# Reordering the opening loads on the sync queue in `joint_attention`

A Trainium2 kernel in raw Bass, reviewed for correctness before it was run.

## The reference

~~~python
import math
import jax, jax.numpy as jnp
from jax import lax
import numpy as np
D_MODEL = 1024
BATCH = 1
SEQ = 1024
DEPTH = 2
DEC_BATCH = 8
DEC_SEQ = 16
PAST_LEN = 2048
CHUNK = 64
HEAD_DIM = 64
ROPE_THETA = 10000.0
NORM_EPS = 1e-6
Q_BLOCK = 128
NEG_INF = -1e30
SCALE = HEAD_DIM ** -0.5
A_Q_HEADS = 8
A_KV_HEADS = 2
A_GROUP = A_Q_HEADS // A_KV_HEADS
WINDOW = 128
WINDOW_CHUNKS = WINDOW // CHUNK
B_HEADS = 4
C_HEADS = 16
FORGET_BIAS_CENTER = 4.0
D_FF = -(-(8 * D_MODEL) // (3 * 256)) * 256
N_EVEN = (DEPTH + 1) // 2
N_ODD = DEPTH // 2
A_Q_W = A_Q_HEADS * HEAD_DIM
A_KV_W = A_KV_HEADS * HEAD_DIM
B_QK_W = 2 * B_HEADS * HEAD_DIM
B_V_W = B_HEADS * 2 * HEAD_DIM
AB_IN = A_Q_W + 2 * A_KV_W + 2 * B_QK_W + B_V_W
AB_OUT = A_Q_W + B_V_W
AB_SPLITS = (A_Q_W, A_Q_W + A_KV_W, A_Q_W + 2 * A_KV_W, A_Q_W + 2 * A_KV_W + B_QK_W, A_Q_W + 2 * A_KV_W + 2 * B_QK_W)
C_W = C_HEADS * HEAD_DIM
C_IN = 3 * C_W + C_HEADS
kernel_name = 'hybrid_streaming_encoder_step'
def _rmsnorm(x, g):
    x32 = x.astype(jnp.float32)
    y = x32 * lax.rsqrt(jnp.mean(x32 * x32, axis=-1, keepdims=True) + NORM_EPS)
    return (y * g.astype(jnp.float32)).astype(x.dtype)
def _rope(x, pos):
    half = HEAD_DIM // 2
    inv_freq = ROPE_THETA ** (-jnp.arange(half, dtype=jnp.float32) / half)
    ang = pos.astype(jnp.float32)[:, None] * inv_freq[None, :]
    cos = jnp.cos(ang)[:, None, :]
    sin = jnp.sin(ang)[:, None, :]
    x32 = x.astype(jnp.float32)
    x1, x2 = x32[..., :half], x32[..., half:]
    return jnp.concatenate([x1 * cos - x2 * sin, x2 * cos + x1 * sin], axis=-1).astype(x.dtype)
def _to_blocks(a):
    b, t = a.shape[:2]
    return jnp.moveaxis(a.reshape((b, t // Q_BLOCK, Q_BLOCK) + a.shape[2:]), 1, 0)
def _from_blocks(a):
    a = jnp.moveaxis(a, 0, 1)
    return a.reshape((a.shape[0], a.shape[1] * a.shape[2]) + a.shape[3:])
def _lambda_init(layer):
    return 0.8 - 0.6 * math.exp(-0.3 * layer)
def _softmax_with_sink(scores, sink):
    s = jnp.broadcast_to(sink.astype(jnp.float32)[:, :, None, None], scores.shape[:-1] + (1,))
    p = jax.nn.softmax(jnp.concatenate([scores, s], axis=-1), axis=-1)
    return p[..., :-1]
def _window_attend_prompt(q, k, v, sink):
    b, t = q.shape[:2]
    n_c = t // CHUNK
    n_s = (WINDOW_CHUNKS + 1) * CHUNK
    qc = q.reshape(b, n_c, CHUNK, A_KV_HEADS, A_GROUP, HEAD_DIM)
    def band(a):
        ac = a.reshape(b, n_c, CHUNK, A_KV_HEADS, HEAD_DIM)
        ap = jnp.pad(ac, ((0, 0), (WINDOW_CHUNKS, 0), (0, 0), (0, 0), (0, 0)))
        return jnp.concatenate([ap[:, j:j + n_c] for j in range(WINDOW_CHUNKS + 1)], axis=2)
    kb, vb = band(k), band(v)
    kpos = (jnp.arange(n_c)[:, None] - WINDOW_CHUNKS) * CHUNK + jnp.arange(n_s)[None, :]
    valid = (kpos >= 0)[None, :, None, None, None, :]
    scores = jnp.einsum('bcqkgd,bcskd->bckgqs', qc, kb).astype(jnp.float32) * SCALE
    scores = jnp.where(valid, scores, NEG_INF)
    p = _softmax_with_sink(scores, sink.reshape(A_KV_HEADS, A_GROUP))
    out = jnp.einsum('bckgqs,bcskd->bcqkgd', p.astype(v.dtype), vb)
    return out.reshape(b, t, A_Q_HEADS, HEAD_DIM)
def _window_attend_general(q, k, v, qpos, kpos, sink):
    b, tq = q.shape[:2]
    qg = q.reshape(b, tq, A_KV_HEADS, A_GROUP, HEAD_DIM)
    scores = jnp.einsum('btkgd,bskd->bkgts', qg, k).astype(jnp.float32) * SCALE
    qc = (qpos // CHUNK)[:, None]
    kc = (kpos // CHUNK)[None, :]
    mask = (kc <= qc) & (kc >= qc - WINDOW_CHUNKS)
    scores = jnp.where(mask, scores, NEG_INF)
    p = _softmax_with_sink(scores, sink.reshape(A_KV_HEADS, A_GROUP))
    out = jnp.einsum('bkgts,bskd->btkgd', p.astype(v.dtype), v)
    return out.reshape(b, tq, A_Q_HEADS, HEAD_DIM)
def _diff_lambda(b_lambda, lam_init):
    l = b_lambda.astype(jnp.float32)
    return jnp.exp(jnp.sum(l[0] * l[1])) - jnp.exp(jnp.sum(l[2] * l[3])) + lam_init
def _diff_attend(q, k, v, qpos, kpos, lam):
    b, tq = q.shape[:2]
    tk = k.shape[1]
    q2 = q.reshape(b, tq, B_HEADS, 2, HEAD_DIM)
    k2 = k.reshape(b, tk, B_HEADS, 2, HEAD_DIM)
    scores = jnp.einsum('bthed,bshed->bhets', q2, k2).astype(jnp.float32) * SCALE
    mask = (kpos // CHUNK)[None, :] <= (qpos // CHUNK)[:, None]
    p = jax.nn.softmax(jnp.where(mask, scores, NEG_INF), axis=-1)
    attn = p[:, :, 0] - lam * p[:, :, 1]
    return jnp.einsum('bhts,bshd->bthd', attn.astype(v.dtype), v)
def _fox_attend(q, k, v, cq, ck, qpos, kpos):
    scores = jnp.einsum('bthd,bshd->bhts', q, k).astype(jnp.float32) * SCALE
    scores = scores + jnp.moveaxis(cq, 1, 2)[..., :, None] - jnp.moveaxis(ck, 1, 2)[..., None, :]
    mask = kpos[None, :] <= qpos[:, None]
    p = jax.nn.softmax(jnp.where(mask, scores, NEG_INF), axis=-1)
    return jnp.einsum('bhts,bshd->bthd', p.astype(v.dtype), v)
def _ab_project(h, w_in, pos):
    b, t, _ = h.shape
    qa, ka, va, qb, kb, vb = jnp.split(h @ w_in, AB_SPLITS, axis=-1)
    qa = _rope(qa.reshape(b, t, A_Q_HEADS, HEAD_DIM), pos)
    ka = _rope(ka.reshape(b, t, A_KV_HEADS, HEAD_DIM), pos)
    va = va.reshape(b, t, A_KV_HEADS, HEAD_DIM)
    qb = _rope(qb.reshape(b, t, 2 * B_HEADS, HEAD_DIM), pos)
    kb = _rope(kb.reshape(b, t, 2 * B_HEADS, HEAD_DIM), pos)
    vb = vb.reshape(b, t, B_HEADS, 2 * HEAD_DIM)
    return qa, ka, va, qb, kb, vb
def _ab_merge(oa, ob, w_sub, lam_init, w_out):
    b, t = oa.shape[:2]
    ob = _rmsnorm(ob, w_sub) * (1.0 - lam_init)
    cat = jnp.concatenate([oa.reshape(b, t, A_Q_W), ob.reshape(b, t, B_V_W)], axis=-1)
    return cat @ w_out
def _mixer_ab_prompt(h, pos, w_in, w_out, sink, b_lambda, w_sub, lam_init):
    qa, ka, va, qb, kb, vb = _ab_project(h, w_in, pos)
    oa = _window_attend_prompt(qa, ka, va, sink)
    lam = _diff_lambda(b_lambda, lam_init)
    ob = _from_blocks(lax.map(lambda blk: _diff_attend(blk[0], kb, vb, blk[1], pos, lam),
                              (_to_blocks(qb), pos.reshape(-1, Q_BLOCK))))
    win = min(WINDOW, h.shape[1])
    return _ab_merge(oa, ob, w_sub, lam_init, w_out), (ka[:, -win:], va[:, -win:], kb, vb)
def _mixer_ab_sample(h, pos, c_ak, c_av, c_bk, c_bv, w_in, w_out, sink, b_lambda, w_sub, lam_init):
    qa, ka, va, qb, kb, vb = _ab_project(h, w_in, pos)
    past = c_bk.shape[1]
    win = c_ak.shape[1]
    ak_all = jnp.concatenate([c_ak, ka], axis=1)
    av_all = jnp.concatenate([c_av, va], axis=1)
    apos = jnp.concatenate([past - win + jnp.arange(win, dtype=jnp.int32), pos])
    oa = _window_attend_general(qa, ak_all, av_all, pos, apos, sink)
    lam = _diff_lambda(b_lambda, lam_init)
    bk_all = jnp.concatenate([c_bk, kb], axis=1)
    bv_all = jnp.concatenate([c_bv, vb], axis=1)
    bpos = jnp.concatenate([jnp.arange(past, dtype=jnp.int32), pos])
    ob = _diff_attend(qb, bk_all, bv_all, pos, bpos, lam)
    return _ab_merge(oa, ob, w_sub, lam_init, w_out), (ak_all[:, -win:], av_all[:, -win:], kb, vb)
def _c_project(h, w_in, b_f):
    b, t, _ = h.shape
    q, k, v, f = jnp.split(h @ w_in, (C_W, 2 * C_W, 3 * C_W), axis=-1)
    q = q.reshape(b, t, C_HEADS, HEAD_DIM)
    k = k.reshape(b, t, C_HEADS, HEAD_DIM)
    v = v.reshape(b, t, C_HEADS, HEAD_DIM)
    logf = jax.nn.log_sigmoid(f.astype(jnp.float32) + b_f.astype(jnp.float32))
    return q, k, v, logf
def _mixer_c_prompt(h, pos, w_in, b_f, w_out):
    b, t, _ = h.shape
    q, k, v, logf = _c_project(h, w_in, b_f)
    c = jnp.cumsum(logf, axis=1)
    o = _from_blocks(lax.map(lambda blk: _fox_attend(blk[0], k, v, blk[1], c, blk[2], pos),
                             (_to_blocks(q), _to_blocks(c), pos.reshape(-1, Q_BLOCK))))
    return o.reshape(b, t, C_W) @ w_out, (k, v, logf)
def _mixer_c_sample(h, pos, c_k, c_v, c_logf, w_in, b_f, w_out):
    b, t, _ = h.shape
    past = c_k.shape[1]
    q, k, v, logf = _c_project(h, w_in, b_f)
    logf_all = jnp.concatenate([c_logf.astype(jnp.float32), logf], axis=1)
    c_all = jnp.cumsum(logf_all, axis=1)
    k_all = jnp.concatenate([c_k, k], axis=1)
    v_all = jnp.concatenate([c_v, v], axis=1)
    kpos = jnp.concatenate([jnp.arange(past, dtype=jnp.int32), pos])
    o = _fox_attend(q, k_all, v_all, c_all[:, past:], c_all, pos, kpos)
    return o.reshape(b, t, C_W) @ w_out, (k, v, logf)
def _swiglu(h, w_in, w_out):
    gate, up = jnp.split(h @ w_in, 2, axis=-1)
    return (jax.nn.silu(gate) * up) @ w_out
def setup_inputs(seed: int = 0) -> dict:
    key = jax.random.key(seed)
    ks = jax.random.split(key, 20)
    def nrm(k, shape, scale=1.0):
        return jax.random.normal(k, shape, jnp.float32) * scale
    win = min(WINDOW, PAST_LEN)
    return {
        'x_prompt': nrm(ks[0], (BATCH, SEQ, D_MODEL)),
        'x_sample': nrm(ks[1], (DEC_BATCH, DEC_SEQ, D_MODEL)),
        'cache_a_k': nrm(ks[2], (N_EVEN, DEC_BATCH, win, A_KV_HEADS, HEAD_DIM)),
        'cache_a_v': nrm(ks[3], (N_EVEN, DEC_BATCH, win, A_KV_HEADS, HEAD_DIM)),
        'cache_b_k': nrm(ks[4], (N_EVEN, DEC_BATCH, PAST_LEN, 2 * B_HEADS, HEAD_DIM)),
        'cache_b_v': nrm(ks[5], (N_EVEN, DEC_BATCH, PAST_LEN, B_HEADS, 2 * HEAD_DIM)),
        'cache_c_k': nrm(ks[6], (N_ODD, DEC_BATCH, PAST_LEN, C_HEADS, HEAD_DIM)),
        'cache_c_v': nrm(ks[7], (N_ODD, DEC_BATCH, PAST_LEN, C_HEADS, HEAD_DIM)),
        'cache_c_logf': jax.nn.log_sigmoid(FORGET_BIAS_CENTER + nrm(ks[8], (N_ODD, DEC_BATCH, PAST_LEN, C_HEADS))),
        'norm_gains': 1.0 + nrm(ks[9], (DEPTH, 4, D_MODEL), 0.02),
        'w_ab_in': nrm(ks[10], (N_EVEN, D_MODEL, AB_IN), D_MODEL ** -0.5),
        'w_ab_out': nrm(ks[11], (N_EVEN, AB_OUT, D_MODEL), AB_OUT ** -0.5),
        'a_sinks': nrm(ks[12], (N_EVEN, A_Q_HEADS), 0.5),
        'b_lambda': nrm(ks[13], (N_EVEN, 4, HEAD_DIM), 0.1),
        'b_subln': 1.0 + nrm(ks[14], (N_EVEN, 2 * HEAD_DIM), 0.02),
        'w_c_in': nrm(ks[15], (N_ODD, D_MODEL, C_IN), D_MODEL ** -0.5),
        'c_forget_bias': FORGET_BIAS_CENTER + nrm(ks[16], (N_ODD, C_HEADS), 0.1),
        'w_c_out': nrm(ks[17], (N_ODD, C_W, D_MODEL), C_W ** -0.5),
        'w_ffn_in': nrm(ks[18], (DEPTH, D_MODEL, 2 * D_FF), D_MODEL ** -0.5),
        'w_ffn_out': nrm(ks[19], (DEPTH, D_FF, D_MODEL), D_FF ** -0.5),
    }
def reference(x_prompt, x_sample, cache_a_k, cache_a_v, cache_b_k, cache_b_v, cache_c_k, cache_c_v,
              cache_c_logf, norm_gains, w_ab_in, w_ab_out, a_sinks, b_lambda, b_subln, w_c_in,
              c_forget_bias, w_c_out, w_ffn_in, w_ffn_out):
    t_p = x_prompt.shape[1]
    t_s = x_sample.shape[1]
    past = cache_b_k.shape[2]
    pos_p = jnp.arange(t_p, dtype=jnp.int32)
    pos_s = past + jnp.arange(t_s, dtype=jnp.int32)
    yp, ys = x_prompt, x_sample
    ap_k, ap_v, bp_k, bp_v, cp_k, cp_v, cp_f = [], [], [], [], [], [], []
    as_k, as_v, bs_k, bs_v, cs_k, cs_v, cs_f = [], [], [], [], [], [], []
    for layer in range(DEPTH):
        g = norm_gains[layer]
        if layer % 2 == 0:
            e = layer // 2
            prm = (w_ab_in[e], w_ab_out[e], a_sinks[e], b_lambda[e], b_subln[e], _lambda_init(layer))
            mp, (ak, av, bk, bv) = _mixer_ab_prompt(_rmsnorm(yp, g[0]), pos_p, *prm)
            ms, (sak, sav, sbk, sbv) = _mixer_ab_sample(_rmsnorm(ys, g[0]), pos_s, cache_a_k[e], cache_a_v[e],
                                                        cache_b_k[e], cache_b_v[e], *prm)
            ap_k.append(ak); ap_v.append(av); bp_k.append(bk); bp_v.append(bv)
            as_k.append(sak); as_v.append(sav); bs_k.append(sbk); bs_v.append(sbv)
        else:
            o = layer // 2
            mp, (ck, cv, cf) = _mixer_c_prompt(_rmsnorm(yp, g[0]), pos_p, w_c_in[o], c_forget_bias[o], w_c_out[o])
            ms, (sck, scv, scf) = _mixer_c_sample(_rmsnorm(ys, g[0]), pos_s, cache_c_k[o], cache_c_v[o],
                                                  cache_c_logf[o], w_c_in[o], c_forget_bias[o], w_c_out[o])
            cp_k.append(ck); cp_v.append(cv); cp_f.append(cf)
            cs_k.append(sck); cs_v.append(scv); cs_f.append(scf)
        yp = yp + _rmsnorm(mp, g[1])
        ys = ys + _rmsnorm(ms, g[1])
        yp = yp + _rmsnorm(_swiglu(_rmsnorm(yp, g[2]), w_ffn_in[layer], w_ffn_out[layer]), g[3])
        ys = ys + _rmsnorm(_swiglu(_rmsnorm(ys, g[2]), w_ffn_in[layer], w_ffn_out[layer]), g[3])
    return (yp, ys,
            jnp.stack(ap_k), jnp.stack(ap_v), jnp.stack(bp_k), jnp.stack(bp_v),
            jnp.stack(cp_k), jnp.stack(cp_v), jnp.stack(cp_f),
            jnp.stack(as_k), jnp.stack(as_v), jnp.stack(bs_k), jnp.stack(bs_v),
            jnp.stack(cs_k), jnp.stack(cs_v), jnp.stack(cs_f))
_drawn_inputs = setup_inputs
def setup_inputs(seed=0):
    import zlib
    import numpy as np
    out = dict(_drawn_inputs(seed))
    spreads = {}
    factors = {'a_sinks': 8.0, 'b_lambda': 3.737, 'b_subln': 2.94}
    for name, (base, spread) in spreads.items():
        noise = np.random.default_rng([zlib.crc32(name.encode()), seed]).standard_normal(out[name].shape)
        drawn = base * np.exp(spread * noise) if base else spread * noise
        out[name] = __import__('jax').numpy.asarray(drawn.astype(out[name].dtype))
    for name, factor in factors.items():
        out[name] = (out[name] * factor).astype(out[name].dtype)
    return out
~~~

## The kernel before

This version passed the check below.

Parts that the change does not touch are left out, as marked.

~~~python
import math
from contextlib import ExitStack, contextmanager
import numpy as np
import concourse.bass as bass
from concourse import mybir
F32 = mybir.dt.float32
F32R = mybir.dt.float32r
BF16 = mybir.dt.bfloat16
ALU = mybir.AluOpType
ACT = mybir.ActivationFunctionType
AX = mybir.AxisListType
P = 128
D = 1024
KT = D // P
PROMPT = 1024
TILES_P = PROMPT // P
TILES = TILES_P + 1
TOKENS = TILES * P
STREAMS, FRAMES, PAST = 8, 16, 2048
DH = 64
HALF = DH // 2
CHUNK = 64
SCALE = DH ** -0.5
EPS = 1e-6
NEG = -1e30
A_Q, A_KV, B_H, C_H = 8, 2, 4, 16
A_GROUP = A_Q // A_KV
AB_IN = A_Q * DH + 2 * A_KV * DH + 3 * 2 * B_H * DH
C_IN = 3 * D + C_H
D_FF = 2816
WIN = 128
LAM_INIT = 0.8 - 0.6 * math.exp(0.0)
QA, KA, VA, QB, KB, VB = 0, 512, 640, 768, 1280, 1792
def rows(ap, count=P):
    return bass.AP(ap.tensor, ap.offset, [[0, count]] + [list(x) for x in ap.ap[1:]])
class Stage:
# ... lines 37 to 45 left out
    def sb(self, name, shape, dtype=F32):
        return self.ctx.enter_context(self.nc.sbuf_tensor(f"{self.name}_{name}", shape, dtype))
    def ps(self, name, shape, dtype=F32):
        return self.ctx.enter_context(self.nc.psum_tensor(f"{self.name}_{name}", shape, dtype))
    def sem(self, name):
        return self.nc.alloc_semaphore(f"{self.name}_{name}")
# ... lines 52 to 64 left out
AB_PIECES = ((KA, 256), (QA, 512), (QB, 512), (KB, 512), (VB, 512))
AB_TURNED = (P, 512, 512, 512, 0)
AB_ROWS = (D, 0, 512, D + P)
AB_KEYS = (KA, KB)
def project_ab(nc, name, x_tile, gain, w, tables, q_hi, q_lo, q_sample, v, k_rows_out, v_rows_out, direct):
# ... lines 70 to 78 left out
    with Stage(nc, name) as st:
# ... lines 80 to 135 left out
        def _(sp):
# ... lines 137 to 145 left out
            load_x(0)
            sp.dma_start(g[:], rows(gain)).then_inc(g_loaded, 16)
            for k in range(KT):
                load_w(0, k)
# ... lines 150 to 363 left out
C_PIECES = ((3 * D - 332, 348, "f"), (D, 512, "k"), (D + 512, 512, "k"), (2 * D, 344, "v"), (2 * D + 344, 348, "v"),
            (0, 512, "q"), (512, 512, "q"))
def project_c(nc, name, ht_hi, ht_lo, w, bias, cache, q_hi, q_lo, q_sample, v, k_out, v_out, logf_prompt, logf_sample, ck, neg_c):
# ... lines 367 to 382 left out
    with Stage(nc, name) as st:
# ... lines 384 to 442 left out
        def _(sp):
# ... lines 444 to 456 left out
            for k in range(KT):
                load_w(0, k)
            sp.dma_start(b[:], rows(bias)).then_inc(b_loaded, 16)
            for k in range(KT):
                load_w(1, k)
# ... lines 462 to 673 left out
def prompt_attention(nc, name, trips, q_rows, k_rows, v_cols, o_cols, hi, lo, y, o, dv, window=False,
                     causal=False, sinks=None, b_lambda=None, ck=None):
    units = 2 * TILES_P
    diff = b_lambda is not None
    first = [max(0, t - 1) if window else 0 for t in range(TILES_P)]
    count = [t + 1 - first[t] for t in range(TILES_P)]
# ... lines 680 to 692 left out
    with Stage(nc, name) as st:
# ... lines 694 to 723 left out
        if diff:
            lam = st.sb("lam", [P, 4, DH])
            lam_sum, lam_exp, neg_lam = st.sb("lam_sum", [P, 2]), st.sb("lam_exp", [P, 2]), st.sb("neg_lam", [P, 1])
            lam_loaded, lam_done, lam_exp_done = (st.sem(n) for n in ("lam_loaded", "lam_done", "lam_exp_done"))
        block = st.block()
        def ahead(step, i, j, more):
# ... lines 730 to 734 left out
        def _(sp):
            if diff:
                sp.dma_start(lam[:], rows(b_lambda.rearrange("(a n) d -> a (n d)", a=1))).then_inc(lam_loaded, 16)
            def load_qk(i, e):
                k, q = bass.ds(k_rows(i, e), DH), bass.ds(q_rows(i, e), DH)
                upper, lower = slice(0, DH), slice(DH, P)
# ... lines 741 to 751 left out
            def load(i, e):
                sp.dma_start(v[:, e], y[0:PROMPT, bass.ds(v_cols(i, e), dv)].rearrange(
                    "(t p) d -> p t d", p=P)).then_inc(loaded[e], 16)
                if sinks is not None:
                    s_i = sinks[0:1, bass.ds(2 * i + e, 1)]
                    sp.dma_start(sink[:, e:e + 1], rows(s_i)).then_inc(loaded[e], 16)
            def store(i, e):
                if diff and e == 0:
# ... lines 760 to 763 left out
            for q in stored:
                sp.nop().then_inc(q, 16)
            load_qk(0, 0)
            load(0, 0)
            load_qk(0, 1)
            load(0, 1)
            for i in range(trips - 1):
                for e in range(2):
                    sp.wait_ge(scores_done, units * i + TILES_P * (e + 1))
                    load_qk(i + 1, e)
                    sp.wait_ge(pv_done, 4 + units * i + TILES_P * (e + 1))
                    load(i + 1, e)
# ... lines 776 to 811 left out
        def _(pe):
# ... lines 813 to 861 left out
            trip(trips - 1, False)
        def copy_group(eng, i, j, odd):
            e, r, t = place(j)
            for g, a, b in unit_groups[r]:
                if g % 2 != odd:
                    continue
                eng.wait_ge(turned_done, group_number(i, e, g) + 1)
                eng.wait_ge(pv_done, units * i + j + 1)
                dst, src = probs_t[:, j % 4, a:b, :], turned[:, odd, 0:b - a, :]
                if odd:
                    eng.activation(dst, src, ACT.Copy).then_inc(copied[1], 1)
                else:
# ... lines 874 to 906 left out
        def _(dve):
# ... lines 908 to 910 left out
            if diff:
                dve.wait_ge(lam_loaded, 16)
                for x in range(2):
                    dve.tensor_tensor_reduce(lam[:, 2 * x, :], lam[:, 2 * x, :], lam[:, 2 * x + 1, :], 1.0, 0.0,
                                             ALU.mult, ALU.add, lam_sum[:, x:x + 1]).then_inc(lam_done, 1)
                dve.wait_ge(lam_exp_done, 1)
# ... lines 917 to 981 left out
def joint_attention(nc, name, groups, hi, lo, k_first, v, v_cols, dv, q_sample, q_first, k_cache, v_cache, k_new, v_new,
                    o, o_first, ck=None, neg_c=None, row_mask=None, selector=None, row_odd=None, b_lambda=None):
    diff = b_lambda is not None
    S = TILES_P
    U = STREAMS * groups
    assert U == (2 * B_H if diff else C_H)
    width, bank = 4 * P, 512
    parts, per = 4, PAST // 4 // P
    span = per * P
    keys = PAST + FRAMES
    tiles = PAST // P + 1
    pairs = 4 * groups
    PG = [(a, min(a + 4, tiles)) for a in range(0, tiles, 4)]
    bank_of = (0, 1, 0, 0, 0)
    steps = S * U
    ring = 2
    Q = 32
    probs_at = ((), (), (), (0, 1), (), (3,), (), ())
    pairs_p = steps // 2
    ahead = {5: range(0, 4), 6: range(4, 8), 7: range(8, 12), 3: range(12, 14), 4: range(14, 16)}
    opening = (range(0), range(0), range(0), range(0, 4), range(4, 10), range(10, 16))
    def turns_at(u, s):
        if u == 0 and s < 6:
            return [(0, t) for t in opening[s]]
        if u == 0:
            return [(1, t) for t in (range(0, 4) if s == 6 else range(4, 12))]
        return [(u if s < 5 else u + 1, t) for t in ahead.get(s, ())]
    order = [3, 4, 2, 5, 1, 6, 0, 7]
    group_of_step = [[(a, min(a + 4, t + 1)) for a in range(0, t + 1, 4)] for t in order]
    def tile_at(n):
        return order[n % S]
    seq, count, emptied = {}, {}, {"act": 0, "dve": 0}
    engine_of = {}
    def use(key, engine, ops=1):
        seq[key] = len(seq)
        emptied[engine] += ops
        count[key], engine_of[key] = emptied[engine], engine
    def use_prompt(n):
        if n < steps:
            for g in range(len(group_of_step[n % S])):
                use(("p", n, g), "act")
    use_prompt(0)
    for u in range(U + 1):
        for s in range(S):
            use_prompt(S * u + s + 1)
            if u < U and s == 5:
                use(("sn", u), "act")
            if 1 <= u <= U and s == 7:
                use(("ot", u - 1), "dve", 1 if diff else 2)
    use(("fin", 0), "dve")
    use(("fin", 1), "act")
    key_at = {r: key for key, r in seq.items()}
    with Stage(nc, name) as st:
        q_rows_lo = P if ck is None else DH + 2
        q_hi, k_both = st.sb("q_hi", [P, 2, PROMPT], F32R), st.sb("k_both", [P, 2, PROMPT], F32R)
        q_lo = st.sb("q_lo", [q_rows_lo, 2, PROMPT], F32R)
        k_hi = k_both if ck is None else st.sb("k_hi", [DH + 2, 2, PROMPT], F32R)
        vp = st.sb("vp", [P, 2, TILES_P, P])
        probs, probs_t = st.sb("probs", [P, 2, PROMPT]), st.sb("probs_t", [P, 2, TILES_P, 2, P])
        out, o_turn = st.sb("out", [P, TILES_P, P]), st.sb("o_turn", [P, 2 * P])
        ident, ident_b, mask = st.sb("ident", [P, P]), st.sb("ident_b", [P, P], BF16), st.sb("mask", [P, P], BF16)
        neg_top = st.sb("neg_top", [P, 4])
        total, inv = st.sb("total", [P, S]), st.sb("inv", [P, S])
        scores_a, scores_b = st.ps("scores_a", [P, bank]), st.ps("scores_b", [P, 2 * bank])
        turned = st.ps("turned", [P, ring, bank])
        pv = st.ps("pv", [P, bank])
        s_ps = st.ps("s_ps", [P, 2, bank])
        o_ps = s_ps[:, 1, 0:P]
        o_back = pv[:, 2 * P:]
        kc, vc = st.sb("kc", [P, 2, parts * per + 1, width]), st.sb("vc", [P, parts, per, width])
        new, turned_new = st.sb("new", [2 * Q, width]), st.sb("turned_new", [2 * Q, width])
        vn, kn, ktn = new[0:FRAMES], new[Q:], turned_new[Q:]
        q_all, q_blocks = st.sb("q_all", [P, 16, P // 2]), st.sb("q_blocks", [P, 8, 2, 2 * FRAMES])
        s_scores = st.sb("s_scores", [P, keys])
        s_probs = s_scores
        s_probs_t = st.sb("s_probs_t", [P, tiles, P])
        s_neg, s_total, s_inv = st.sb("s_neg", [P, 4]), st.sb("s_total", [P, 2]), st.sb("s_inv", [P, 2])
        out_t, s_out = st.sb("out_t", [P, pairs, P]), s_probs[:, 0:pairs * P]
        o_rows = st.sb("o_rows", [P, P])
        qk_loaded, v_loaded, stored = st.sems("qk_loaded", 2), st.sems("v_loaded", 2), st.sems("stored", 4)
        kc_loaded, vc_loaded = st.sems("kc_loaded", 2 * parts), st.sems("vc_loaded", parts)
        (setup, turn_done, act_emptied, dve_emptied, scores_done, neg_done, exp_done, pv_done, inv_done, o_copied, back_done, out_done, pt_done, pt_copied) = (
            st.sem(n) for n in ("setup", "turn_done", "act_emptied", "dve_emptied", "scores_done", "neg_done",
                                "exp_done", "pv_done", "inv_done", "o_copied", "back_done", "out_done", "pt_done", "pt_copied"))
        (q_loaded, new_loaded, vnew_loaded, q_done, kt_done, ktn_done, s_done, s_copied, s_max_done, s_neg_done, s_exp_done, s_total_done, s_inv_done, s_pv_done,
         scaled, s_stored) = (st.sem(n) for n in (
             "q_loaded", "new_loaded", "vnew_loaded", "q_done", "kt_done", "ktn_done", "s_done", "s_copied", "s_max_done", "s_neg_done", "s_exp_done", "s_total_done",
             "s_inv_done", "s_pv_done", "scaled", "s_stored"))
        emptied_sem = {"act": act_emptied, "dve": dve_emptied}
        n_qk_loads = 6 if ck is None else 7
        if diff:
            lam = st.sb("lam", [P, 4, DH])
            lam_sum, lam_exp = st.sb("lam_sum", [P, 2]), st.sb("lam_exp", [P, 2])
            neg_lam, odd, weight = st.sb("neg_lam", [P, 2]), st.sb("odd", [P, 1]), st.sb("weight", [P, 1])
            inv_lam = st.sb("inv_lam", [P, S])
            o_first_head = st.sb("o_first_head", [P, 4, FRAMES])
            lam_loaded, lam_done, lam_exp_done, inv_lam_done, o_half = (
                st.sem(n) for n in ("lam_loaded", "lam_done", "lam_exp_done", "inv_lam_done", "o_half"))
        else:
            bias = st.sb("bias", [P, 2, bank + FRAMES])
            halves = st.sb("halves", [P, DH])
            later, select = st.sb("later", [P, FRAMES]), st.sb("select", [P, P])
            bias_loaded, later_loaded = st.sems("bias_loaded", 2), st.sem("later_loaded")
        block = st.block()
        def scores_of(n):
            return scores_a[:] if n % 2 == 0 else scores_b[:]
        def stream_of(u):
            return u % STREAMS
        def columns_of(u):
            return slice(u // STREAMS * width, (u // STREAMS + 1) * width)
        def frames_of(u):
            return slice(stream_of(u) * FRAMES, (stream_of(u) + 1) * FRAMES)
        def last_use(n):
            return seq[("p", n, len(group_of_step[n % S]) - 1)]
        @block.sync
        def _(sp):
            def load_qk(h):
                e = h % 2
                if h >= 2:
                    sp.wait_ge(scores_done, S * (h - 1))
                q, k = slice(q_first + h * DH, q_first + (h + 1) * DH), slice(k_first + h * DH, k_first + (h + 1) * DH)
                upper, lower = slice(0, DH), slice(DH, P)
                sp.dma_start(k_both[upper, e].bitcast(F32), hi[k]).then_inc(qk_loaded[e], 16)
                sp.dma_start(q_hi[upper, e].bitcast(F32), hi[q]).then_inc(qk_loaded[e], 16)
                sp.dma_start(k_both[lower, e].bitcast(F32), lo[k]).then_inc(qk_loaded[e], 16)
                sp.dma_start(q_hi[lower, e].bitcast(F32), hi[q]).then_inc(qk_loaded[e], 16)
                sp.dma_start(q_lo[upper, e].bitcast(F32), lo[q]).then_inc(qk_loaded[e], 16)
                if ck is None:
                    sp.dma_start(q_lo[lower, e].bitcast(F32), lo[q]).then_inc(qk_loaded[e], 16)
                else:
                    sp.dma_start(k_hi[upper, e].bitcast(F32), hi[k]).then_inc(qk_loaded[e], 16)
                    sp.dma_start(k_hi[DH:DH + 2, e].bitcast(F32), ck[h]).then_inc(qk_loaded[e], 16)
            def load_v(p):
                if p >= 2:
                    sp.wait_ge(pv_done, S * (p - 1))
                c = v_cols(2 * p)
                sp.dma_start(vp[:, p % 2], v[0:PROMPT, c:c + P].rearrange("(t p) d -> p t d", p=P)).then_inc(
                    v_loaded[p % 2], 16)
            def store(k):
                p, j = k // S, k % 4
                a, b = order[2 * j], order[2 * j + 1]
                c = o_first + p * P
                both = slice(a, b + 1, b - a)
                sp.wait_ge(out_done, 2 * (k + 1))
                sp.dma_start(o[0:PROMPT, c:c + P].rearrange("(t p) d -> p t d", p=P)[:, both],
                             out[:, both]).then_inc(stored[j], 16)
            def load_keys(u):
                if u >= 2:
                    sp.wait_ge(s_done, 2 * (u - 1))
                for x in range(parts):
                    sp.dma_start(kc[:, u % 2, 1 + per * x:1 + per * (x + 1)],
                                 k_cache[stream_of(u), x * span:(x + 1) * span, columns_of(u)].rearrange(
                                     "(t p) c -> p t c", p=P)).then_inc(kc_loaded[u % 2 * parts + x], 16)
            def load_new_keys(u):
                if u >= 1:
                    sp.wait_ge(ktn_done, u)
                sp.dma_start(kn[0:FRAMES], k_new[frames_of(u), columns_of(u)]).then_inc(new_loaded, 16)
            def load_bias(u):
                if diff:
                    return
                if u >= 2:
                    sp.wait_ge(s_done, 2 * (u - 1))
                    sp.wait_ge(turn_done, seq[("sn", u - 2)] + 1)
                first = stream_of(u) * C_H + 8 * (u // STREAMS)
                for a in range(4):
                    sp.dma_start(bias[Q * a:Q * a + 8, u % 2, 0:bank],
                                 neg_c[first:first + 8, a * bank:(a + 1) * bank]).then_inc(bias_loaded[u % 2], 16)
                sp.dma_start(bias[Q:Q + 8, u % 2, bank:], neg_c[first:first + 8, PAST:]).then_inc(bias_loaded[u % 2], 16)
            def load_values(u):
                if u >= 1:
                    sp.wait_ge(s_pv_done, u)
                sp.dma_start(vn[:], v_new[frames_of(u), columns_of(u)]).then_inc(vnew_loaded, 16)
                for x in range(parts):
                    sp.dma_start(vc[:, x], v_cache[stream_of(u), x * span:(x + 1) * span, columns_of(u)].rearrange(
                        "(t p) c -> p t c", p=P)).then_inc(vc_loaded[x], 16)
            def load_q(g):
                if g >= 1:
                    sp.wait_ge(q_done, 8 * g)
                first, streams = q_first + g // 2 * width, slice(g % 2 * P // 2, (g % 2 + 1) * P // 2)
                for a in range(4):
                    sp.dma_start(q_all[Q * a:Q * a + Q], q_sample[first:first + width, streams].rearrange(
                        "(j p) n -> p j n", p=Q)).then_inc(q_loaded, 16)
            load_qk(0)
            load_v(0)
            load_qk(1)
            load_keys(0)
            if diff:
                sp.dma_start(lam[:], rows(b_lambda.rearrange("(a n) d -> a (n d)", a=1))).then_inc(lam_loaded, 16)
                sp.dma_start(odd[:], row_odd).then_inc(lam_loaded, 16)
            load_q(0)
            sp.wait_ge(setup, 14)
            if not diff:
                sp.dma_start(later[:], row_mask).then_inc(later_loaded, 16)
                for a in range(4):
                    sp.dma_start(select[Q * a:Q * a + 8], selector[0:8]).then_inc(later_loaded, 16)
            load_bias(0)
            load_new_keys(0)
            load_v(1)
            for u in range(U):
                done = S * (u // 2)
                if u + 1 < U:
                    load_keys(u + 1)
                    load_bias(u + 1)
                    load_new_keys(u + 1)
                    if (u + 1) % 4 == 0:
                        load_q((u + 1) // 4)
                if u % 2 == 0 and u >= 2:
                    store(done - 1)
                if u % 2 == 1:
                    store(done + 4)
                if u + 2 < U:
                    load_qk(u + 2)
                load_values(u)
                if u % 2 == 1:
                    store(done + 5)
                    store(done + 6)
                    if u + 3 < U:
                        load_v((u + 3) // 2)
            store(pairs_p - 1)
            for j in range(4):
                sp.wait_ge(stored[j], 16 * (U // 2))
            sp.wait_ge(dve_emptied, count[("fin", 0)])
            sp.wait_ge(act_emptied, count[("fin", 1)])
            sp.dma_start(o[PROMPT:TOKENS, o_first:o_first + pairs * P], s_out[:]).then_inc(s_stored, 16)
            sp.wait_ge(s_stored, 16)
        @block.gpsimd
        def _(pool):
            pool.memset(ident[:], 0.0).then_inc(setup, 1)
            pool.wait_ge(setup, 1)
            pool.affine_select(out=ident[:], in_=ident[:], compare_op=ALU.not_equal, fill=1.0, base=0,
                               pattern=[[-1, P]], channel_multiplier=1).then_inc(setup, 1)
            pool.wait_ge(setup, 2)
            pool.memset(mask[:], 0.0).then_inc(setup, 1)
            pool.wait_ge(setup, 3)
            if diff:
                pool.memset(mask[0:CHUNK, CHUNK:P], NEG).then_inc(setup, 1)
            else:
                pool.affine_select(out=mask[:], in_=mask[:], compare_op=ALU.is_ge, fill=NEG, base=0,
                                   pattern=[[-1, P]], channel_multiplier=1).then_inc(setup, 1)
            pool.wait_ge(setup, 4)
            pool.tensor_copy(ident_b[:], ident[:]).then_inc(setup, 1)
            if not diff:
                pool.wait_ge(setup, 5)
                pool.tensor_copy(halves[0:DH], ident[0:DH, 0:DH]).then_inc(setup, 1)
                pool.wait_ge(setup, 6)
                pool.tensor_copy(halves[DH:P], ident[DH:P, DH:P]).then_inc(setup, 1)
            else:
                pool.nop().then_inc(setup, 2)
            pool.wait_ge(setup, 7)
            if ck is not None:
                ones = probs[DH:DH + 2, 0]
                pool.memset(ones, 1.0).then_inc(setup, 1)
                for e in range(2):
                    pool.wait_ge(setup, 8 + e)
                    pool.tensor_copy(q_lo[DH:DH + 2, e], ones).then_inc(setup, 1)
                pool.wait_ge(setup, 10)
                pool.memset(bias[:], 0.0).then_inc(setup, 1)
                pool.wait_ge(setup, 11)
                pool.memset(select[:], 0.0).then_inc(setup, 1)
            else:
                pool.nop().then_inc(setup, 5)
            pool.wait_ge(setup, 12)
            pool.memset(kn, 0.0).then_inc(setup, 1)
            pool.wait_ge(setup, 13)
            pool.memset(q_blocks[:], 0.0).then_inc(setup, 1)
        @block.tensor
        def _(pe):
            def ring_slot(key):
                r = seq[key]
                if r >= ring:
                    old = key_at[r - ring]
                    pe.wait_ge(emptied_sem[engine_of[old]], count[old])
                return turned[:, r % ring]
            def wait_emptied(wanted):
                for engine in ("act", "dve"):
                    most = max([count[key] for key in wanted if engine_of[key] == engine], default=0)
                    if most:
                        pe.wait_ge(emptied_sem[engine], most)
            def score(n):
                if n >= steps:
                    return
                h, t = n // S, tile_at(n)
                e = h % 2
                if n % S == 0:
                    pe.wait_ge(qk_loaded[e], 16 * n_qk_loads * (h // 2 + 1))
                if n >= 2:
                    pe.wait_ge(exp_done, n - 1)
                size = (t + 1) * P
                dst, query = scores_of(n), slice(t * P, (t + 1) * P)
                for a in range(0, size, 512):
                    b = min(a + 512, size)
                    pe.matmul(dst[:, a:b], q_hi[:, e, query], k_both[:, e, a:b], start=True, stop=False)
                    pe.matmul(dst[:, a:b], q_lo[:, e, query], k_hi[:, e, a:b], start=False, stop=(b < size))
                pe.matmul(dst[:, size - P:size], ident_b[:], mask[:], start=False, stop=True).then_inc(scores_done, 1)
            def turn(n):
                if n >= steps:
                    return
                pe.wait_ge(exp_done, n + 1)
                for g, (a, b) in enumerate(group_of_step[n % S]):
                    slot = ring_slot(("p", n, g))
                    for x in range(a, b):
                        last = pe.transpose(slot[:, (x - a) * P:(x - a + 1) * P], probs[:, n % 2, x * P:(x + 1) * P], ident[:])
                    last.then_inc(turn_done, 1)
            def attend(k):
                if not 0 <= k < pairs_p:
                    return
                h, t = 2 * k // S, tile_at(2 * k)
                if k % S == 0:
                    pe.wait_ge(v_loaded[h // 2 % 2], 16 * (h // 4 + 1))
                wait_emptied([("p", n, g) for n in (2 * k, 2 * k + 1) for g in range(len(group_of_step[n % S]))])
                if k >= 1:
                    pe.wait_ge(o_copied, k)
                    pe.wait_ge(out_done, 2 * k)
                first = 0 if diff else h % 2 * dv
                for x in range(tile_at(2 * k + 1) + 1):
                    part = 0 if diff else x % 2 * dv
                    e = 0 if x <= t else 1
                    last = pe.matmul(pv[part:part + dv, e * P:2 * P], vp[:, h // 2 % 2, x, first:first + dv],
                                     probs_t[:, k % 2, x, e:2, :].rearrange("p e q -> p (e q)"),
                                     start=(x < P // dv), stop=(x > tile_at(2 * k + 1) - P // dv), skip_group_check=True)
                last.then_inc(pv_done, 1)
            def turn_back(k):
                if not 0 <= k < pairs_p:
                    return
                pe.wait_ge(o_copied, k + 1)
                for e in range(2):
                    src = o_turn[:, e * P:(e + 1) * P]
                    if diff:
                        last = pe.transpose(o_back[:, e * P:(e + 1) * P], src, ident[:])
                    else:
                        held = DH if tile_at(2 * k + e) == 0 else P
                        last = pe.matmul(o_back[:, e * DH:(e + 1) * DH], src[0:held], halves[0:held], start=True, stop=True)
                last.then_inc(back_done, 1)
            def score_keys(u, pair):
                if pair == 0:
                    pe.wait_ge(kt_done, parts * per * (u + 1))
                    if u:
                        pe.wait_ge(scaled, u)
                pe.wait_ge(s_copied, 4 * u + 2 * pair)
                for step in range(4 if diff else 5):
                    for c in range(4):
                        for a in (2 * pair, 2 * pair + 1):
                            rows_a, hb = slice(Q * a, Q * a + Q), 4 * c + step
                            if step < 4:
                                weights = q_blocks[rows_a, hb // 2, hb % 2]
                                moving = kc[rows_a, u % 2, 0:parts * per, Q * hb:Q * hb + Q]
                            else:
                                weights = select[rows_a, Q * c:Q * c + Q]
                                moving = bias[rows_a, u % 2, 0:bank].rearrange("p (t r) -> p t r", r=Q)
                            last = pe.matmul(s_ps[Q * c:Q * c + Q, a % 2].rearrange("p (t r) -> p t r", r=Q), weights, moving,
                                             start=(step == 0), stop=(step == (3 if diff else 4)), skip_group_check=True,
                                             tile_position=(Q * a, Q * c))
                last.then_inc(s_done, 1)
            def score_new(u):
                if u == 0:
                    pe.wait_ge(setup, 14)
                    if not diff:
                        pe.wait_ge(later_loaded, 80)
                pe.wait_ge(ktn_done, u + 1)
                pe.wait_ge(q_done, 2 * (u + 1))
                if not diff:
                    pe.wait_ge(bias_loaded[u % 2], 80 * (u // 2 + 1))
                slot = ring_slot(("sn", u))
                for step in range(4 if diff else 5):
                    for c in range(4):
                        hb = 4 * c + step
                        if step < 4:
                            weights, moving = q_blocks[Q:2 * Q, hb // 2, hb % 2], ktn[:, Q * hb:Q * hb + FRAMES]
                        else:
                            weights, moving = select[Q:2 * Q, Q * c:Q * c + Q], bias[Q:2 * Q, u % 2, bank:]
                        last = pe.matmul(slot[Q * c:Q * c + Q, 0:FRAMES], weights, moving, start=(step == 0),
                                         stop=(diff and step == 3), skip_group_check=True, tile_position=(Q, Q * c))
                if not diff:
                    last = pe.matmul(slot[:, 0:FRAMES], ident[:], later[:], start=False, stop=True, skip_group_check=True)
                last.then_inc(turn_done, 1)
            def turn_probs(u, gi):
                a, b = PG[gi]
                pe.wait_ge(s_exp_done, 2 * u + (1 if b <= per * 2 else 2))
                pe.wait_ge(s_copied, 4 * (u + 1))
# ... lines 1361 to 1520 left out
        def _(dve):
# ... lines 1522 to 1623 left out
            def products_lambda():
                dve.wait_ge(lam_loaded, 32)
                for x in range(2):
                    dve.tensor_tensor_reduce(lam[:, 2 * x, :], lam[:, 2 * x, :], lam[:, 2 * x + 1, :], 1.0, 0.0,
                                             ALU.mult, ALU.add, lam_sum[:, x:x + 1]).then_inc(lam_done, 1)
            def weights_lambda():
# ... lines 1630 to 1633 left out
                dve.wait_ge(lam_done, 4)
                dve.tensor_scalar(weight[:], odd[:], neg_lam[:, 1:2], 1.0, ALU.mult, ALU.add).then_inc(lam_done, 1)
                dve.wait_ge(lam_done, 5)
            maximum(0)
# ... lines 1638 to 1671 left out
def sample_window(nc, name, q_sample, k_cache, v_cache, k_new, v_new, sinks, o):
# ... lines 1673 to 1675 left out
    with Stage(nc, name) as st:
# ... lines 1677 to 1703 left out
        def _(sp):
# ... lines 1705 to 1709 left out
            for h in range(A_Q):
                sp.dma_start(sink[h * FRAMES:(h + 1) * FRAMES], rows(sinks[0:1, h:h + 1], FRAMES)).then_inc(sink_loaded, 16)
            sp.dma_start(vc[:], v_cache.rearrange("b k c -> k b c")).then_inc(v_loaded, 16)
            sp.dma_start(vn[:], v_new.rearrange("(b f) c -> f b c", f=FRAMES)).then_inc(v_loaded, 16)
# ... lines 1714 to 1811 left out
def merge(nc, name, o, w, gain, x_in, x_out, gain_next, ht_hi, ht_lo, load_next, subnorm=None):
    with Stage(nc, name) as st:
# ... lines 1814 to 1840 left out
        def _(sp):
# ... lines 1842 to 1850 left out
            if subnorm is not None:
                sp.dma_start(gs[:], rows(subnorm)).then_inc(g_loaded, 16)
            sp.dma_start(g[:], rows(gain)).then_inc(g_loaded, 16)
            sp.dma_start(g_next[:], rows(gain_next)).then_inc(g_loaded, 16)
            for k in range(KT):
                if k >= len(raw):
# ... lines 1857 to 2069 left out
def feed_forward(nc, name, x_in, ht_hi, ht_lo, first_raw, first_loaded, w_in, w_out, gain, x_out, gain_next=None):
# ... lines 2071 to 2073 left out
    with Stage(nc, name) as st:
# ... lines 2075 to 2109 left out
        def _(sp):
# ... lines 2111 to 2124 left out
            load_x(0)
            sp.dma_start(g, rows(gain)).then_inc(g_loaded, 16)
            if following:
                sp.dma_start(g_next, rows(gain_next)).then_inc(g_loaded, 16)
            load_x(1)
            for t in range(TILES):
# ... lines 2131 to 2345 left out
def rope_table():
    prompt = np.arange(PROMPT)
    samples = np.tile(PAST + np.arange(FRAMES), STREAMS)
# ... lines 2349 to 2367 left out
def build(nc, a, out):
    x1, x2, x3 = (nc.dram_tensor(f"x{i}", (TOKENS, D), F32, kind="Internal").ap() for i in range(1, 4))
    v_ab = nc.dram_tensor("v_ab", (TOKENS, 640), F32, kind="Internal").ap()
    v_c = nc.dram_tensor("v_c", (TOKENS, D), F32, kind="Internal").ap()
    hi_ab, lo_ab = (nc.dram_tensor(n, (13 * P, PROMPT), F32, kind="Internal").ap() for n in ("hi_ab", "lo_ab"))
    hi_c, lo_c = (nc.dram_tensor(n, (2 * D, PROMPT), F32, kind="Internal").ap() for n in ("hi_c", "lo_c"))
    qs_ab, qs_c = (nc.dram_tensor(n, (D, P), F32, kind="Internal").ap() for n in ("qs_ab", "qs_c"))
    o_ab, o_c = (nc.dram_tensor(n, (TOKENS, D), F32, kind="Internal").ap() for n in ("o_ab", "o_c"))
    ck = nc.dram_tensor("ck", (C_H, 2, PROMPT), F32, kind="Internal").ap()
    neg_c = nc.dram_tensor("neg_c", (P, PAST + FRAMES), F32, kind="Internal").ap()
    ka_new = nc.dram_tensor("ka_new", (P, A_KV * DH), F32, kind="Internal").ap()
# ... lines 2379 to 2420 left out
    joint_attention(nc, "jb", 1, hi_ab, lo_ab, D + P, v_ab, lambda h: P + h // 2 * P, P, qs_ab, 512,
                    by_stream(a["cache_b_k"]), by_stream(a["cache_b_v"]), flat(out["b_k_sample"]), v_ab[samples, P:],
                    o_ab, A_Q * DH, row_odd=a["odd_heads"], b_lambda=a["b_lambda"][0])
    with Stage(nc, "m0") as st:
        ht_hi, ht_lo = columns(st)
# ... lines 2426 to 2444 left out
INPUTS = ["x_prompt", "x_sample", "cache_a_k", "cache_a_v", "cache_b_k", "cache_b_v", "cache_c_k",
          "cache_c_v", "cache_c_logf", "norm_gains", "w_ab_in", "w_ab_out", "a_sinks", "b_lambda",
          "b_subln", "w_c_in", "c_forget_bias", "w_c_out", "w_ffn_in", "w_ffn_out"]
OUTPUTS = [
# ... lines 2449 to 2458 left out
def kernel(**inputs):
# ... lines 2460 to 2464 left out
    a = {n: nc.dram_tensor(f"in_{n}", x.shape, F32, kind="ExternalInput").ap() for n, x in arrays.items()}
    out = {n: nc.dram_tensor(f"out_{n}", shape, F32, kind="ExternalOutput").ap() for n, shape in OUTPUTS}
# ... lines 2467 to 2470 left out
~~~

## The change

The change reorders the DMAs that `joint_attention` issues before its unit loop, so that what the first unit needs soonest is requested first. The first sample queries and the first stream's new keys now go out right behind head 0's queries, keys and values. Head 1, the first cached keys, the second value pair and the lambda inputs follow after the setup wait. The amount of data, the destination buffers and the semaphore counts stay the same; only the issue order on the sync engine moves.

~~~diff
--- before.py
+++ after.py
@@ -1162,22 +1162,22 @@
                     sp.dma_start(q_all[Q * a:Q * a + Q], q_sample[first:first + width, streams].rearrange(
                         "(j p) n -> p j n", p=Q)).then_inc(q_loaded, 16)
             load_qk(0)
             load_v(0)
-            load_qk(1)
-            load_keys(0)
-            if diff:
-                sp.dma_start(lam[:], rows(b_lambda.rearrange("(a n) d -> a (n d)", a=1))).then_inc(lam_loaded, 16)
-                sp.dma_start(odd[:], row_odd).then_inc(lam_loaded, 16)
             load_q(0)
+            load_new_keys(0)
             sp.wait_ge(setup, 14)
             if not diff:
                 sp.dma_start(later[:], row_mask).then_inc(later_loaded, 16)
                 for a in range(4):
                     sp.dma_start(select[Q * a:Q * a + 8], selector[0:8]).then_inc(later_loaded, 16)
             load_bias(0)
-            load_new_keys(0)
+            load_qk(1)
+            load_keys(0)
             load_v(1)
+            if diff:
+                sp.dma_start(lam[:], rows(b_lambda.rearrange("(a n) d -> a (n d)", a=1))).then_inc(lam_loaded, 16)
+                sp.dma_start(odd[:], row_odd).then_inc(lam_loaded, 16)
             for u in range(U):
                 done = S * (u // 2)
                 if u + 1 < U:
                     load_keys(u + 1)
~~~

## The check

The check is the build for the chip, then a run in the instruction-level simulator with its race detector on. The run must end, and the outputs must be finite and agree with the reference within bounds. The ways it can end:

A. it passes
B. a data race: two accesses to the same memory (SBUF, PSUM or DRAM) that nothing orders, a PSUM bank conflict among them
C. a semaphore race: a wait that different increments can meet, or an increment or clear that is not ordered with a wait and can change what the wait sees
D. deadlock or hang: instructions wait on each other for ever, whether the build finds the cycle, the simulator stops, or the run times out
E. NaN or inf turns up in an output or on the way
F. wrong values: finite, but they differ from the reference by more than the check allows
G. a read of memory that was never written or still holds another tile's data, or an access out of bounds
H. the build refuses the kernel: no space, an operand or instruction that the hardware rules do not allow, or a check of the builder such as low-precision accumulation
I. the chip stops the program with an error

## The review, before the run

Only the sync engine's prologue changes. The question is which loads crossed `sp.wait_ge(setup, 14)`, and what that wait was ordering.

**Loads moved behind the wait**
- `load_qk(1)`, `load_keys(0)` and the two lambda DMAs now issue after setup 14.
- Pool's setup chain waits only on `setup`, so it never needs these loads and no cycle forms.
- In the diff call `setup` runs 1 to 5, then 7 and 12 through the two nops, then 13 and 14. In the other call it rises by one to 14. The wait is met in both.
- At these indices `load_qk(1)`, `load_keys(0)`, `load_v(1)` and `load_bias(0)` carry no wait of their own.

**Semaphore counts**
- `lam_loaded` still reaches 32 and `later_loaded` 80.
- `qk_loaded[e]` still gets 6 or 7 increments of 16 per head. `kc_loaded`, `q_loaded` and `new_loaded` receive the same increments as before.
- `qk_loaded` and `v_loaded` are split by parity, so moving head 1 and value pair 1 cannot satisfy head 0's waits.

**Loads ahead of the wait**
- `load_qk(0)`, `load_v(0)` and `load_q(0)` were already there. `load_q` writes `q_all`, while Pool clears `q_blocks`, a different tensor.
- Where `ck` is given, Pool writes `q_lo[DH:DH + 2, e]` and the DMA writes `q_lo[upper, e]`, rows 0 to 63. These are disjoint.
- `later`, `select` and `bias` loads stay behind the wait, so the clears of `select` and `bias` still precede them.

**`load_new_keys(0)`, the place that deserves the least trust**
- It was behind the wait and is now in front of it.
- It issues `sp.dma_start(kn[0:FRAMES], k_new[frames_of(u), columns_of(u)])`. With `kn = new[Q:]`, `Q = 32` and `FRAMES = 16`, it writes partitions 32 to 47 of `new`, all 512 columns.
- Pool runs `pool.memset(kn, 0.0).then_inc(setup, 1)`, the increment from 12 to 13, over partitions 32 to 63 and the same columns.
- The two writes overlap on 16 partitions × 2048 bytes.
- At `u = 0` the guard `if u >= 1: sp.wait_ge(ktn_done, u)` is skipped. Before the DMA sync has run only `load_qk(0)`, `load_v(0)` and `load_q(0)`, none of which waits.
- Pool never waits on `new_loaded`. Neither side waits for the other, so this is an unordered write against write.
- The Trainium skill, "Trainium Architecture — The Big Picture", says engines run independently and synchronise only through semaphores.
- Probable timing gives no ordering. In the diff call 11 DMAs precede this one and Pool has a few small operations, so the clear may well land first with correct values. A race detector judges order rather than luck. If the clear lands last, the first stream's new keys become zero.

**A second loss of order**
- The transpose into `turned_new` reads `kn`, probably all 32 rows, and rows 48 to 63 are written only by the memset.
- Formerly `new_loaded` reaching 16 implied setup 14, because the DMA was issued after that wait. Now it implies nothing about the memset.
- The vector code is not shown, so an explicit `setup` wait there may cover the read. `pe.wait_ge(setup, 14)` in `score_new` orders only the tensor engine. Even with a vector-side wait, the overlap between DMA and memset remains.

**Later trips**
- For `u >= 1` the load is issued in the unit loop, behind `sp.wait_ge(setup, 14)`, and the memset runs once, so only trip 0 is exposed. Both the diff call and the forget-gate call have it.

**Other areas**
- Shapes, dtypes, PSUM banks, SBUF size and numerics are untouched, so the build has nothing new to refuse.

Chances: A 5%, B 87%, C 1%, D 1%, E 1%, F 2%, G 3%, H 0%, I 0%.

Forecast: B

## The result

The version failed with a data race.

~~~text
RaceCondition: Single-core race (core 0)
WRITE(jb_new) without proper synchronization with prior op WRITE(jb_new) which is Pool instruction #113, but this WRITE is only synchronized with Pool instructions through #107. The current op is SDMA packets on HWDGE queue of SP (qSPDynamicHW) engines 0,1,2,3,4,5,6,7,8,9,10,11,12,13,14,15 (#272 on engine 0).
Prior Instruction I-5709 :  PL Memset wait:S[jb_setup]>=12 out=[dt.float32@jb_new_set+16384:[[512, 32], [1, 512]]] mode=Const constant=0  update:S[jb_setup]++1
Current Instruction I-5491 :  SP DMACopy out=[dt.float32@jb_new_set+16384:[[512, 16], [1, 512]]] in=[dt.float32@out_b_k_sample_set:[[512, 16], [1, 512]]] queue=qSPDynamicHW mode=Copy oob_is_err=True cce_op=AluOpType.bypass single_packet=False ant_dge_precooked=True  update:S[jb_new_loaded]+=16
~~~

## The repair

A later version passed the same check. Against the failing version:

~~~diff
--- before.py
+++ after.py
@@ -1158,20 +1158,20 @@
                 if g >= 1:
                     sp.wait_ge(q_done, 8 * g)
                 first, streams = q_first + g // 2 * width, slice(g % 2 * P // 2, (g % 2 + 1) * P // 2)
                 for a in range(4):
                     sp.dma_start(q_all[Q * a:Q * a + Q], q_sample[first:first + width, streams].rearrange(
                         "(j p) n -> p j n", p=Q)).then_inc(q_loaded, 16)
             load_qk(0)
             load_v(0)
             load_q(0)
+            sp.wait_ge(setup, 14)
             load_new_keys(0)
-            sp.wait_ge(setup, 14)
             if not diff:
                 sp.dma_start(later[:], row_mask).then_inc(later_loaded, 16)
                 for a in range(4):
                     sp.dma_start(select[Q * a:Q * a + 8], selector[0:8]).then_inc(later_loaded, 16)
             load_bias(0)
             load_qk(1)
             load_keys(0)
             load_v(1)
             if diff:
~~~

## Why

**The fault.** Two writers of the same bytes have no order between them.

Pool clears the new-key half of `new` once: `pool.memset(kn, 0.0).then_inc(setup, 1)`, with `kn = new[Q:]` and `Q = 32`. The sync engine fills the first 16 rows of that half with `sp.dma_start(kn[0:FRAMES], k_new[frames_of(u), columns_of(u)]).then_inc(new_loaded, 16)`.

In the version before the change, `load_new_keys(0)` stood after `sp.wait_ge(setup, 14)`. The change moved it up, directly behind `load_q(0)` and ahead of that wait. Its own guard, `if u >= 1: sp.wait_ge(ktn_done, u)`, is skipped at `u = 0`. The loads before it, `load_qk(0)`, `load_v(0)` and `load_q(0)`, carry no wait on trip 0 either. Nothing in the sync stream therefore holds the DMA until the clear is done, and nothing in Pool's chain waits on `new_loaded`.

**The message.** A row of `new` is 512 elements, so the offset in `jb_new_set+16384` is 16384 / 512 = partition 32. The memset covers `[[512, 32], [1, 512]]`, which is partitions 32 to 63. The DMA covers `[[512, 16], [1, 512]]`, which is partitions 32 to 47.

The memset is the one that waits for `S[jb_setup]>=12`, and its increment takes `setup` to 13. The DMA reads `out_b_k_sample`, the `k_new` argument of the `"jb"` call, and raises `jb_new_loaded`. The message identifies the memset as Pool #113 and says the DMA is ordered only through Pool #107.

If nops and waits are not numbered, the five compute instructions before the clear in the diff call are #108 to #112. Then #107 is the last Pool instruction before this chain. That numbering is an inference.

The tool names the memset as the prior op. The race was reported because no order was enforced; nothing shows that the values were wrong in that run.

**The repair.** One line moves: `sp.wait_ge(setup, 14)` now stands directly above `load_new_keys(0)`. `setup` cannot reach 14 until the memset of `q_blocks` has run. That memset waits for 13, and 13 is the increment of the `kn` memset. The DMA is therefore issued only after the clear completes.

This cures the race rather than silencing the check. It also restores the older implication that `new_loaded` reaching 16 means the whole of `kn` has been cleared, rows 48 to 63 included.

**Unrelated lines.** Moving `load_qk(1)`, `load_keys(0)` and the two lambda loads behind the wait has nothing to do with the fault; they stay moved in the passing version. `load_new_keys(0)` also keeps its place ahead of `load_bias(0)`. Only its crossing of the wait mattered.

**Not settled.** The run stopped in the `"jb"` call. The forget-gate call has the same order by its code, but its own failure was not run. The read of `kn`, which the review takes to be a transpose on the vector engine, is not printed, so whether it had a `setup` wait of its own cannot be told. Any time gained by the reorder is not shown.

## On a chip

Yes, it could do harm on a chip: if the clear lands after the DMA and before the keys are read, some or all of the new keys loaded for unit 0 become zero and its scores for those keys are finite but wrong. This rests on the code and on the Trainium skill, "Trainium Architecture — The Big Picture", which says that engines run in parallel, are ordered only by semaphores, and that unsynchronised access to the same memory is a real hazard. How often the bad order would occur is not shown.

## The review in hindsight

The review was right. The deciding step was to list which loads had crossed `sp.wait_ge(setup, 14)` in each direction, then to ask of each load moved ahead of it whether Pool also writes its destination.

For `load_new_keys(0)` it resolved the alias `kn = new[Q:]` to partitions and found 32 to 47 inside the cleared 32 to 63. It noted that the guard is skipped at `u = 0`. The tool message gives the same two instructions and the same rows.

It also kept probable timing apart from order. It said the clear "may well land first with correct values" and still forecast a race. The message does name the memset as the prior op, which fits that remark. The second worry, the read of rows 48 to 63 by the transpose, was left open for want of the vector code, and the result does not decide it.

## What to carry to other kernels

When a load is moved across a semaphore wait, list every buffer it writes and every other engine's write to or read of those bytes, one-time clears included. Resolve slice aliases to partition ranges first. A wait does not hold back what its engine issued before it, and a wait that looks meant for later loads may also be the only thing ordering an initial memset against a DMA. Check the first trip separately, because guards such as `if u >= 1` leave it with no wait of its own.
